# A change to a kernel

A Trainium2 kernel in raw Bass. Each change is traced through the code before it is run; then its result is given, and at the end why.

## The inputs

From the reference program:

~~~python
D_MODEL = 1024
BATCH = 1
SEQ = 256
DEPTH = 2
N_MIXERS = 2
N_POOL_GROUPS = 4
POOL_GROUP = D_MODEL // N_POOL_GROUPS
POOL_WINDOWS = (2, 4, 8, 16)
N_HEADS = 16
QK_NOPE = 64
QK_ROPE = 32
V_HEAD = 64
Q_LORA = D_MODEL // 4
KV_LORA = D_MODEL // 8
ROPE_THETA = 10000.0
D_FF = 11 * D_MODEL // 4
Q_BLOCK = 128
EPS = 1e-6
N_MOD = 9
N_POOL_LAYERS = (DEPTH + 1) // 2
N_MLA_LAYERS = DEPTH // 2
ATTN_SCALE = (QK_NOPE + QK_ROPE) ** -0.5
DEPTH_2 = 1
N_HEADS_A = 8
N_KV_HEADS_A = 2
HEAD_DIM_A = 64
IDX_HEADS = 8
IDX_DIM = 64
TOPK_MAX = 256
CONV_CH = 512
CONV_WIDTH = 31
N_MEM = 256
MEM_HEADS = 4
MEM_HEAD_DIM = 128
N_BRANCHES = 3
N_GROUPS = 4
EXPERTS_PER_GROUP = 8
N_EXPERTS = N_GROUPS * EXPERTS_PER_GROUP
TOP_K_INNER = 2
D_FF_EXPERT = 256
IN_COLS = sum(SPLIT_SIZES)
_drawn_inputs = setup_inputs
def setup_inputs(seed=0):
    out = dict(first_inputs(seed))
    for name, value in second_inputs(seed + 1).items():
        if name != "x":
            out[name + "_2"] = value
    return out
def setup_inputs(seed=0):
    import zlib
    import numpy as np
    out = dict(_drawn_inputs(seed))
    spreads = {}
    factors = {'pool_b': 2.883,
     'mla_q_norm': 4.269,
     'g_mix_2': 3.305,
     'b_gate_2': 8.0,
     'g_qa_2': 8.0,
     'g_ka_2': 8.0,
     'g_idx_k_2': 5.437,
     'conv_b_2': 8.0,
     'ln_g_2': 15.05,
     'ln_b_2': 37.712,
     'g_mem_2': 8.0,
     'g_qm_2': 8.0,
     'g_km_2': 8.0,
     'b_rg_2': 64.0,
     'b_re_2': 58.167,
     'g_ffn_2': 7.681}
    for name, (base, spread) in spreads.items():
        noise = np.random.default_rng([zlib.crc32(name.encode()), seed]).standard_normal(out[name].shape)
        drawn = base * np.exp(spread * noise) if base else spread * noise
        out[name] = __import__('jax').numpy.asarray(drawn.astype(out[name].dtype))
    for name, factor in factors.items():
        out[name] = (out[name] * factor).astype(out[name].dtype)
    return out
~~~

## The kernel

This version passes the check below. Parts that the changes do not touch are left out, as marked.

~~~python
from contextlib import ExitStack
import numpy as np
import concourse.bass as bass
from concourse import mybir
F32 = mybir.dt.float32
F32R = mybir.dt.float32r
I32 = mybir.dt.int32
AF = mybir.ActivationFunctionType
ALU = mybir.AluOpType
AX_X = mybir.AxisListType.X
P = 128
T = 2
S = 256
D = 1024
KD = D // P
# ... lines 16 to 20 left out
NFF = 11
# ... lines 22 to 30 left out
ADA_ORDER = [(i, j) for i in range(2) for j in range(18)]
ADA_AT, ADA_GAP = {}, {}
_left = ADA_ORDER[4:]
for _i, _s, _n, _g in ((0, 0, 11, 3), (0, 1, 6, 2), (1, 0, 2, 2)):
    for _b in range(_n):
        ADA_AT[(_i, _s, _b if _n > 6 else _b + 2)] = _left.pop(0)
    if _g == 3:
        ADA_POOL = [_left.pop(0) for _ in range(3)]
# ... lines 39 to 46 left out
    def put(self, *name):
        self.n += 1
        if name:
            self.same(*name)
        return 1
# ... lines 52 to 66 left out
class Engine:
    def __init__(self, e, sem, values, end):
        self.e, self.sem, self.values, self.end = e, sem, values, end
        self.top = {}
        self.unit_at = self.chunk_at = self.split_at = 0
        self.later, self.rate, self.after = Later(), 1.5, None
        self.holder = {}
    def wait_ge(self, sem, value):
        if value > self.top.get(sem.name, 0):
            self.e.wait_ge(sem, value)
            self.top[sem.name] = value
    def own(self):
        self.wait_ge(self.sem, self.values.n)
    def frees(self, bank, sem, values, *name):
        self.holder[bank] = (sem, values, name)
# ... lines 82 to 92 left out
    def add(self, step, name=None):
        self.steps.append([step, next(step), name])
# ... lines 95 to 110 left out
def plan(I):
# ... lines 112 to 115 left out
    def block(key, w, c0, n, K=KD):
        for k0 in range(0, K, 4):
            rows(key, w, k0, 4, c0, n)
    def wide(key, w, r0):
        v = w[r0:r0 + 256, :].rearrange("(k p) n -> p k n", p=P)
        chunks.append((key, [(v, 0)], 2, D, True))
    def ada(i, j):
        for k0 in (0, 4):
            rows(("ada", i, j), I["ada_w"][i], k0, 4, j * 512, 512, conv=False)
    def ffn(i, s):
        w = I["ffn_w_in"][i, s].rearrange("(k p) (g n) -> p k g n", p=P, g=2)
        for b in range(NFF):
            for k0 in (0, 4):
                pieces = [(w[:, k0:k0 + 4, g, b * 256:(b + 1) * 256], g * 256) for g in (0, 1)]
                chunks.append((("fi", i, s, b), pieces, 4, 512, True))
            if b:
                wide(("fo", i, s, b - 1), I["ffn_w_out"][i, s], (b - 1) * 256)
# ... lines 133 to 143 stand in the diff
    for a in ADA_GAP[0, 0]:
        ada(*a)
    ffn(0, 1)
    for a in ADA_GAP[0, 1]:
        ada(*a)
    ffn(1, 0)
    for a in ADA_GAP[1, 0]:
        ada(*a)
    block(("mi",), I["mla_w_in"][0], 0, 416)
    ada(*ADA_MLA[0])
# ... lines 154 to 158 left out
    ada(*ADA_MLA[1])
    for k in range(4):
        wide(("mo",), I["mla_w_o"][0], k * 256)
    for a in ADA_MLA[2:]:
        ada(*a)
    ffn(1, 1)
    for c0, n in PROJ:
        block(("pj",), I["w_in_2"][0], c0, n)
    for g in (0, 2, 1):
        for c in range(2):
            block(("gt",), I["w_in_2"][0], GATE0 + g * 1024 + c * 512, 512)
# ... lines 170 to 175 left out
    for _ in range(2):
        for b in range(32):
            block(("mu", b), I["w_up_2"][0, b], 0, 512)
# ... lines 179 to 182 left out
    for m, (key, pieces, kk, n, conv) in enumerate(chunks):
# ... lines 184 to 186 left out
def build(nc, I, out_ap):
    ctx = ExitStack()
    with ctx:
        def sb(name, shape, dt=F32):
            return ctx.enter_context(nc.sbuf_tensor(name, shape, dt))
        def sem(name):
            return ctx.enter_context(nc.semaphore(name))
        pe_done, act_done, dve_done = sem("pe_done"), sem("act_done"), sem("dve_done")
        tp, ta, tv = Values(), Values(), Values()
        PS = ctx.enter_context(nc.psum_tensor("banks", [P, 8, 512], F32))
        PB = [PS[:, i, :] for i in range(8)]
# ... lines 198 to 200 left out
        ident = sb("ident", [P, P])
        x = sb("x", [P, T, D])
        hh = sb("hh", [P, KD, S], F32R)
        hl = sb("hl", [P, KD, S], F32R)
        Gs = sb("Gs", [P, 3, D])
        G = [Gs[:, i, :] for i in range(3)]
# ... lines 207 to 212 left out
        full = sb("full", [P, 2, 512])
        ab = sb("ab", [P, 6, 2, KD])
        ngc = sb("ngc", [P, 96])
        cc = sb("cc", [P, 48])
        sc = sb("sc", [P, KD])
        st = sb("st", [P, 280])
        flag = st[:, 276:278].bitcast(I32)
        comb = Gs[:, 0, 0:64].rearrange("p (t n) -> p t n", t=T)
        AR = sb("arena", [P, ARENA])
# ... lines 222 to 244 left out
        xn = Arena()(T, D)
        xf = xn.rearrange("p a b -> p (a b)")
        XN_END = T * D
# ... lines 248 to 250 left out
        stk0, stk1, stk2 = G[2][0:8, 256:384], G[2][0:96, 0:128], G[2][0:48, 128:256]
        SMALL = (("mla_q_norm", 2), ("mla_kv_norm", 1), ("g_mix_2", 8), ("conv_b_2", 4),
                 ("ln_g_2", 4), ("ln_b_2", 4), ("g_mem_2", 8))
        where, NSMALL = {}, 0
        for nm, n_rows in SMALL:
            where[nm] = NSMALL
            NSMALL += n_rows
        def col(nm, k):
            return cc[:, where[nm] + k:where[nm] + k + 1]
        A = Arena(XN_END)
        hp = A(KD, 272)
# ... lines 262 to 264 left out
        pbb = A(D)
        psb = A(D)
        mrow = zT.rearrange("p (a b) c -> p a (b c)", a=T)
# ... lines 268 to 319 left out
        ysb = A(D)
        xo = A(T, D)
# ... lines 322 to 325 left out
        for u, (m, h, kk, n) in enumerate(units):
# ... lines 327 to 329 left out
        for m, c in enumerate(chunks):
            fills[m % NRAW] += 16 * len(c[1])
            landed.append(fills[m % NRAW])
        def take_unit(eng, key):
            u = eng.unit_at
# ... lines 335 to 337 left out
            eng.unit_at += 1
# ... lines 339 to 346 left out
        def stream(sp, lo, hi):
            for m in range(lo, hi):
                if m >= NRAW:
                    if chunks[m - NRAW][4]:
                        sp.wait_ge(dve_done, tv("lo", unit_of[m - NRAW, 1]))
                    else:
                        sp.wait_ge(pe_done, tp("raw", m - NRAW))
                key, pieces, kk, n, conv = chunks[m]
                slot = raw[m % NRAW][:, 0:kk * n].rearrange("p (k n) -> p k n", n=n)
                for v, c0 in pieces:
                    sp.e.dma_start(slot[:, :, c0:c0 + v.shape[-1]], v).then_inc(ring[m % NRAW], 16)
# ... lines 358 to 363 left out
        def split_high(act, upto):
            while may_split(act, upto):
                u = act.split_at
                m, h, kk, n = units[u]
                w, r = kk * n, u % NUNIT
                act.wait_ge(ring[m % NRAW], landed[m])
                if u >= NUNIT:
                    act.wait_ge(pe_done, tp("used", u - NUNIT))
                act.e.activation(uh[r][:, 0:w], raw[m % NRAW][:, h * w:(h + 1) * w], AF.Copy).then_inc(
                    act_done, ta.put("hi", u))
                act.split_at += 1
        def split_low(dve, upto):
            while may_split(dve, upto):
                u = dve.split_at
                m, h, kk, n = units[u]
                w, r = kk * n, u % NUNIT
                dve.wait_ge(act_done, ta("hi", u))
                dve.e.tensor_tensor(ul[r][:, 0:w], raw[m % NRAW][:, h * w:(h + 1) * w], uh[r][:, 0:w].bitcast(F32),
                                    ALU.subtract).then_inc(dve_done, tv.put("lo", u))
                dve.split_at += 1
# ... lines 384 to 409 left out
        def linear(pe, key, K, lhi, llo, ready, banks, first=True, last=True, mid=None, tiles=T, done=None):
# ... lines 411 to 440 left out
        def loaded(name):
            if name not in L:
                L[name] = sem(f"load_{name}")
            return L[name]
        def skip_raw(eng, key):
            take_raw(eng, key)
        def idle(*weights):
            for w in weights:
                yield w
        def ada_parts_pe(pe, a, b):
            i, j = a
            r = i * 18 + j
            got = [take_raw(pe, ("ada", i, j)) for _ in range(2)]
            pe.wait_ge(loaded("ident"), 16)
            pe.wait_ge(loaded("ada_b"), 16)
            pe.take(b)
            pe.e.matmul(PB[b][0:32, :], ident[0:36, r:r + 1].to_broadcast([36, 32]), adab[0:36, :],
                        start=True, stop=False)
            pe.wait_ge(act_done, ta("sc"))
            for k in range(KD):
                m, w = got[k // 4]
                g = (k + 1) % 4
                pe.wait_ge(ring[m % NRAW], landed[m])
                mm = pe.e.matmul(PB[b][32 * g:32 * g + 32, :], sc[:, k:k + 1].to_broadcast([P, 32]), w[:, k % 4, :],
                                 start=(k < 3), stop=(k >= 4))
                if k % 4 == 3:
                    mm.then_inc(pe_done, tp.put("raw", m))
            tp.same("ada_p", a)
            pe.frees(b, act_done, ta, "ada_c", a)
        def ada_skip(eng, a):
            for _ in range(2):
                skip_raw(eng, ("ada",) + a)
        def ada_copy_act(act, a, b, buf):
            act.wait_ge(pe_done, tp("ada_p", a))
            act.own()
            act.e.activation(buf, PB[b], AF.Copy).then_inc(act_done, ta.put("ada_c", a))
        def ada_total_pe(pe, a, b, buf):
            pe.wait_ge(act_done, ta("ada_c", a))
            pe.wait_ge(loaded("sum4"), 16)
            pe.take(b)
            pe.e.matmul(PB[b], sum4[:, :], buf, start=True, stop=True).then_inc(pe_done, tp.put("ada_t", a))
            pe.frees(b, dve_done, tv, "ada_e", a)
        def ada_end_dve(dve, a, b):
            i, j = a
            s, kind, half = i * 3 + j // 6, (j // 2) % 3, j % 2
            dve.wait_ge(pe_done, tp("ada_t", a))
            if kind == 2:
                g = G[s % 3][:, half * 512:half * 512 + 512]
                dve.wait_ge(loaded(f"G{s}"), 16)
                dve.e.scalar_tensor_tensor(g, PB[b], 1.0, g, ALU.add, ALU.mult).then_inc(
                    dve_done, tv.put("ada_e", a))
                return
            d = full[:, 1, :].rearrange("p (a b) -> p a b", b=P)
            dst = ab[:, s, 1 - kind, half * 4:half * 4 + 4]
            dve.own()
            dve.e.tensor_tensor(d, PB[b].rearrange("p (a b) -> p a b", b=P),
                                ident[:, :].unsqueeze(1).to_broadcast([P, 4, P]), ALU.mult).then_inc(
                dve_done, tv.put())
            dve.own()
            dve.e.tensor_reduce(dst, d, AX_X, ALU.add).then_inc(dve_done, tv.put())
            if kind == 1:
                gc_ = ngc[:, i * 48 + (s % 3) * 16 + half * 4:i * 48 + (s % 3) * 16 + half * 4 + 4]
                dve.own()
                dve.e.scalar_tensor_tensor(dst, dst, 1.0, gc_, ALU.add, ALU.mult).then_inc(dve_done, tv.put())
            tv.same("ada_e", a)
# ... lines 506 to 533 left out
        def rstd_dve(dve, q, dst, ss, n, weight=1.0):
            c = ss.shape[-1]
            v, r, a = st[:, 128:128 + c], st[:, 160:160 + c], st[:, 192:192 + c]
            w = 1.0 / (weight * weight)
            dve.own()
            dve.e.tensor_scalar(v, ss, w / n, w * EPS, ALU.mult, ALU.add).then_inc(dve_done, tv.put("v", q))
            dve.wait_ge(act_done, ta("root", q))
            dve.e.reciprocal(r, r).then_inc(dve_done, tv.put())
            dve.own()
            dve.e.scalar_tensor_tensor(a, r, -0.5, r, ALU.mult, ALU.mult).then_inc(dve_done, tv.put())
            dve.own()
            dve.e.tensor_tensor(a, a, v, ALU.mult).then_inc(dve_done, tv.put())
            dve.own()
            dve.e.scalar_tensor_tensor(dst, a, 1.5, r, ALU.add, ALU.mult).then_inc(dve_done, tv.put("rstd", q))
        def rstd_act(act, q, c):
            act.wait_ge(dve_done, tv("v", q))
            act.e.activation(st[:, 160:160 + c], st[:, 128:128 + c], AF.Sqrt).then_inc(act_done, ta.put("root", q))
        def squares_act(act, dst, src, *name, junk=full[:, :, :].rearrange("p a b -> p (a b)")):
            act.own()
            act.e.activation(junk, src, AF.Square, accum_out=dst).then_inc(act_done, ta.put(*name))
        def diag_act(act, q, wait_x, **kw):
            for t in range(T):
                wait_x(t)
                squares_act(act, st[:, 4 + t:5 + t], x[:, t, :], "xsq", q, t, **kw)
            rstd_act(act, ("diag", q), T)
        def diag_dve(dve, q):
            dve.wait_ge(act_done, ta("xsq", q, 1))
            rstd_dve(dve, ("diag", q), st[:, 6:8], st[:, 4:6], D)
            dve.own()
            for t in range(T):
                dve.e.tensor_scalar(dgx[t], ident[:, :], st[:, 6 + t:7 + t], None, ALU.mult).then_inc(
                    dve_done, tv.put("dg", q, t))
        def turn_pe(pe, q, K, src, ready, bk=(4, 5, 6, 7), diag=False, last=("tl",), by=None):
            ready()
            pe.wait_ge(loaded("ident"), 16)
            for g in range(K // 2):
                b = bk[g % 4]
                pe.take(b)
                for k in range(2):
                    for t in range(T):
# ... lines 574 to 576 left out
                        else:
                            mm = pe.e.transpose(o, src(t, 2 * g + k), ident[:, :])
                mm.then_inc(pe_done, tp.put("T", q, g))
                sem_, values = by or (dve_done, tv)
                pe.frees(b, sem_, values, last[0], q, g)
# ... lines 582 to 590 left out
        def plain_dve(dve, q, K, dst_h, dst_l, bk=(4, 5, 6, 7)):
            for g in range(K // 2):
                dve.wait_ge(act_done, ta("th", q, g))
                dve.e.tensor_tensor(dst_l[:, 2 * g:2 * g + 2, :], bank_parts(bk[g % 4]),
                                    dst_h[:, 2 * g:2 * g + 2, :].bitcast(F32), ALU.subtract).then_inc(
                    dve_done, tv.put("tl", q, g))
        def scaled_act(act, q, K, dst):
            for g in range(K // 2):
# ... lines 599 to 601 left out
                split_high(act, act.unit_at + g + 1)
        def low_dve(dve, q, g, dst_h, dst_l):
            dve.wait_ge(act_done, ta("th", q, g))
            dve.e.tensor_tensor(dst_l[:, 2 * g:2 * g + 2, :], full_parts(g), dst_h[:, 2 * g:2 * g + 2, :].bitcast(F32),
                                ALU.subtract).then_inc(dve_done, tv.put("tl", q, g))
        def scaled_dve(dve, q, K, dst_h, dst_l, scale, bias, bk=(4, 5, 6, 7)):
            for g in range(K // 2):
# ... lines 609 to 617 left out
                split_low(dve, dve.unit_at + g + 1)
            low_dve(dve, q, K // 2 - 1, dst_h, dst_l)
        def parts_ready(pe, q):
            return lambda k: pe.wait_ge(dve_done, tv("tl", q, k // 2))
        def pre_pe(pe, s, gap=()):
# ... lines 623 to 625 left out
            gap_totals_pe(pe, gap)
            turn_pe(pe, s, KD, lambda t, k: x[:, t, k * P:(k + 1) * P], ready, diag=True, last=("tf",))
        def pre_act(act, s, gap=(), first=False):
            act.later.flush()
            if not first:
                diag_act(act, s, lambda t: act.wait_ge(dve_done, tv("x", s - 1, t)))
            gap_copies_act(act, gap)
            scaled_act(act, s, KD, hh)
        def pre_dve(dve, s, gap=(), first=False):
            dve.later.flush()
            if not first:
                diag_dve(dve, s)
            gap_totals_dve(dve, gap)
            scaled_dve(dve, s, KD, hh, hl, lambda k: ab[:, s, 0, k:k + 1], lambda k: ab[:, s, 1, k:k + 1])
        def post_act(act, s, *name):
            act.wait_ge(loaded("sum4"), 16)
            act.e.activation(st[:, 258:259], sum4[:, 0:1], AF.Sqrt).then_inc(act_done, ta.put())
            act.wait_ge(pe_done, tp(*name))
            squares_act(act, st[:, 4:5], ypsum2(0), "sq", s, 0)
            act.wait_ge(dve_done, tv("mul", s, 1))
            squares_act(act, st[:, 5:6], ypsum2(1), "sq", s, 1)
            rstd_act(act, ("post", s), T)
        def post_dve(dve, s, weight, *name):
            dve.wait_ge(pe_done, tp(*name))
            dve.own()
            dve.e.tensor_tensor(xn[:, 1, :], ypsum2(1), G[s % 3], ALU.mult).then_inc(dve_done, tv.put("mul", s, 1))
            dve.wait_ge(act_done, ta("sq", s, 0))
            dve.e.tensor_tensor(xn[:, 0, :], ypsum2(0), G[s % 3], ALU.mult).then_inc(dve_done, tv.put("mul", s, 0))
            dve.wait_ge(act_done, ta("sq", s, 1))
            update_dve(dve, s, weight)
        def update_dve(dve, s, weight):
            rstd_dve(dve, ("post", s), st[:, 6:8], st[:, 4:6], D, weight)
            dve.own()
            for t in range(T):
                dve.e.scalar_tensor_tensor(x[:, t, :], xn[:, t, :], st[:, 6 + t:7 + t], x[:, t, :], ALU.mult,
                                           ALU.add).then_inc(dve_done, tv.put("x", s, t))
        def y_frees(pe, *name):
            for t in range(T):
                for b in YB[t]:
                    pe.frees(b, dve_done, tv, *name)
        def ffn_pe(pe, q, nb, up, down, ready, between):
            def spread(b):
                pe.wait_ge(dve_done, tv("ug", q, b, 1))
                pe.take(6)
                for f in range(2):
                    for t in range(T):
                        mm = pe.e.transpose(PB[6][:, f * S + t * P:f * S + (t + 1) * P],
                                            ug[b % 2][:, t, f * P:(f + 1) * P], ident[:, :])
                mm.then_inc(pe_done, tp.put("gT", q, b))
                pe.frees(6, dve_done, tv, "gl", q, b)
            def outp(b):
                n = b % 2
                linear(pe, down(b), 2, lambda k, t: gT_h[n][:, k, t * P:(t + 1) * P],
                       lambda k, t: gT_l[n][:, k, t * P:(t + 1) * P],
                       lambda k: pe.wait_ge(dve_done, tv("gl", q, b)), YB, first=(b == 0), last=(b == nb - 1),
                       done=("out", q, b))
            for b in range(nb):
                linear(pe, up(b), KD, lh, ll, ready, [[AB[0]], [AB[1]]],
                       mid=(lambda b=b: spread(b - 1)) if b else None, done=("h", q, b))
                for t in range(T):
                    pe.frees(AB[t], dve_done, tv, "ug", q, b, t)
                if b:
                    outp(b - 1)
                between(b)
            spread(nb - 1)
            outp(nb - 1)
        def ffn_act(act, q, nb, up, down, between):
# ... lines 693 to 698 left out
            for b in range(nb):
# ... lines 700 to 703 left out
                for t in range(T):
                    act.e.activation(sg[:, t, :], PB[AB[t]][:, 0:256], AF.Silu).then_inc(
# ... lines 706 to 708 left out
                between(b)
            spread(nb - 1)
            units_act(act, down(nb - 1), 2)
        def ffn_dve(dve, q, nb, up, down, between, combine=False):
# ... lines 713 to 718 left out
            for b in range(nb):
# ... lines 720 to 731 left out
                    units_dve(dve, down(b - 1), 2)
                between(b)
            spread(nb - 1)
            units_dve(dve, down(nb - 1), 2)
        def up_key(i, s):
            return lambda b: ("fi", i, s, b)
        def down_key(i, s):
# ... lines 739 to 755 stand in the diff
                    act.wait_ge(dve_done, tv("tl", q, 3))
# ... lines 757 to 772 stand in the diff
        def gap_parts_pe(pe, pieces):
            for n, a in enumerate(pieces):
                ada_parts_pe(pe, a, 6 + n)
        def gap_skip(eng, pieces):
            for a in pieces:
                ada_skip(eng, a)
        START_BUFS = [full[:, 0, :]] + wide_bufs
        x_junk = AR[:, XN_END + 2 * D:XN_END + 3 * D]
        def start_pe(pe):
            pe.wait_ge(loaded("ident"), 16)
            pe.wait_ge(loaded("c"), 16)
            pe.e.transpose(PB[7][:, 0:8], stk0, ident[0:8, 0:8]).then_inc(pe_done, tp.put("cT"))
# ... lines 785 to 875 stand in the diff
                if g == 2:
                    for n, a in enumerate(ADA_POOL):
                        ada_total_pe(pe, a, POOL_BANKS[n], wide_bufs[n])
                for t in range(T):
                    b, c0 = YB[t][g // 2], (g % 2) * 256
                    if g % 2 == 0:
                        pe.take(b)
# ... lines 883 to 886 left out
                    for k in range(2):
                        mm = pe.e.matmul(PB[b][:, c0:c0 + 256], zT[:, 2 * g + k, t * P:(t + 1) * P], w[:, 2 * g + k, :],
                                         start=False, stop=(k == 1))
            mm.then_inc(pe_done, tp.put("raw", m))
            tp.same("pool")
            for t in range(T):
                for h in range(2):
# ... lines 894 to 899 stand in the diff
            skip_raw(act, ("pw",))
            gap_skip(act, ADA_GAP[0, 0])
            act.wait_ge(loaded("sum4"), 16)
            act.e.activation(st[:, 258:259], sum4[:, 0:1], AF.Sqrt).then_inc(act_done, ta.put())
            for t in range(T):
                act.wait_ge(dve_done, tv("yp", t, 1))
# ... lines 906 to 911 stand in the diff
                for k in range(2):
                    kk = 2 * g + k
                    dve.e.tensor_scalar(hp[:, kk, 8:264], bank_parts(g)[:, k, :], ab[:, 1, 0, kk:kk + 1],
                                        ab[:, 1, 1, kk:kk + 1], ALU.mult, ALU.add).then_inc(dve_done, tv.put())
                tv.same("tf", 1, g)
            for a in ADA_POOL:
                ada_skip(dve, a)
            skip_raw(dve, ("pw",))
            dve.wait_ge(loaded("pool"), 48)
            for g in range(4):
                src, n = hp[:, 2 * g:2 * g + 2, :], 272
# ... lines 923 to 936 left out
                dve.e.tensor_tensor(z, z, hp[:, 2 * g:2 * g + 2, 8:264], ALU.subtract).then_inc(
                    dve_done, tv.put("z", g))
                if g == 2:
                    for n, a in enumerate(ADA_POOL):
                        ada_end_dve(dve, a, POOL_BANKS[n])
# ... lines 942 to 966 left out
        class Heads:
            def __init__(self, q, nh, hd, vd, q_row, k_row, kshare, v_row, o_row, scale, pr, pT, masked=False):
# ... lines 969 to 972 left out
                self.m2 = [st[:, 96:98], st[:, 98:100]]
                self.sums, self.rs = st[:, 64:64 + 2 * nh], st[:, 224:224 + 2 * nh]
        def heads_pe(pe, A, ready):
            q, hd, vd = A.q, A.hd, A.vd
            def zero(h):
                ready()
                pe.take(6)
                for t in range(T):
                    pe.e.transpose(PB[6][0:hd, t * P:(t + 1) * P], A.q_row(h, t), ident[:, :])
                for t in range(T):
                    mm = pe.e.transpose(PB[6][0:hd, S + t * P:S + (t + 1) * P], A.k_row(h // A.kshare, t), ident[:, :])
                mm.then_inc(pe_done, tp.put("qkT", q, h))
                pe.frees(6, act_done, ta, "qk", q, h)
            def one(h):
# ... lines 987 to 993 left out
                if A.masked:
                    pe.frees(b, dve_done, tv, "sm", q, h)
                else:
                    pe.frees(b, act_done, ta, "exp", q, h)
            def two(h):
# ... lines 999 to 1001 left out
                for c in range(2):
                    for t in range(T):
                        mm = pe.e.transpose(PB[7][:, c * S + t * P:c * S + (t + 1) * P],
                                            A.pr[i][:, t * S + c * P:t * S + (c + 1) * P], ident[:, :])
                mm.then_inc(pe_done, tp.put("prT", q, h))
                pe.frees(7, act_done, ta, "pT", q, h)
# ... lines 1008 to 1028 left out
            for t in range(T):
                for hb in range((A.nh * vd + 511) // 512):
                    pe.frees(YB[t][hb], dve_done, tv, "o", q, t, hb)
# ... lines 1032 to 1099 left out
        def mla_pe(pe):
            pre_pe(pe, 4, ADA_GAP[1, 0])
            linear(pe, ("mi",), KD, lh, ll, parts_ready(pe, 4), [[AB[0]], [AB[1]]], done=("lat",))
            for t in range(T):
                pe.frees(AB[t], dve_done, tv, "lat", t)
            ada_parts_pe(pe, ADA_MLA[0], 1)
            pe.wait_ge(dve_done, tv("latn", 1))
            for k in range(3):
                b = 6 if k < 2 else 7
                pe.take(b)
                for t in range(T):
                    mm = pe.e.transpose(PB[b][:, (k % 2) * S + t * P:(k % 2) * S + (t + 1) * P],
                                        lat[:, t, k * P:(k + 1) * P], ident[:, :])
                mm.then_inc(pe_done, tp.put("latT", k))
                pe.frees(b, dve_done, tv, "cT", k)
            pe.wait_ge(dve_done, tv("cT", 2))
            for n, nm in enumerate(("mla_w_uk", "mla_w_uv")):
                m, w = take_raw(pe, (nm,))
                pe.wait_ge(ring[m % NRAW], landed[m])
                for t in range(T):
                    for c in range(2):
# ... lines 1121 to 1127 left out
                        else:
                            mm.then_inc(pe_done, tp.put("kv", n, t, c))
# ... lines 1130 to 1157 left out
        def mla_act(act):
# ... lines 1159 to 1161 left out
            for t in range(T):
                act.wait_ge(dve_done, tv("lat", t))
                for c, (a, n) in enumerate(LAT):
                    squares_act(act, st[:, 10 + 2 * c + t:11 + 2 * c + t], lat[:, t, a:a + n], "latsq", t, c,
                                junk=full[:, 1, 0:n])
# ... lines 1167 to 1169 left out
            for n, nm in enumerate(("mla_w_uk", "mla_w_uv")):
                skip_raw(act, (nm,))
                for t in range(T):
                    for c in range(2):
                        src = PB[YB[t][c]]
                        act.wait_ge(pe_done, tp("kv", n, t, c))
# ... lines 1176 to 1180 left out
                        kc.then_inc(act_done, ta.put("kv", n, t, c))
# ... lines 1182 to 1198 left out
        def mla_dve(dve):
# ... lines 1200 to 1214 left out
            for k in range(3):
                b = 6 if k < 2 else 7
                dve.wait_ge(pe_done, tp("latT", k))
                dve.e.tensor_scalar(cqT[:, k, :] if k < 2 else ckT, PB[b][:, (k % 2) * S:(k % 2) * S + S],
                                    col("mla_q_norm", k) if k < 2 else col("mla_kv_norm", 0), None,
                                    ALU.mult).then_inc(dve_done, tv.put("cT", k))
            for nm in ("mla_w_uk", "mla_w_uv"):
                skip_raw(dve, (nm,))
            dve.wait_ge(loaded("rope16"), 16)
# ... lines 1224 to 1280 left out
        def norm_dve(dve, q, ready):
# ... lines 1282 to 1293 left out
            for t in range(T):
# ... lines 1295 to 1298 left out
                for a, n, g in gains:
                    yield n * hd * 1.1e-3
                    dve.wait_ge(loaded("gains"), 16 * 5)
# ... lines 1302 to 1304 left out
        def rope_steps_dve(dve, key, a, n, ready):
            for t in range(T):
                yield n * 0.22
                dve.wait_ge(loaded("rope32"), 16)
# ... lines 1309 to 1365 left out
        def index_dve(dve):
# ... lines 1367 to 1382 left out
            dve.wait_ge(loaded("cap"), 16)
# ... lines 1384 to 1419 left out
        def taps_act(act, taps, n):
            for i, (k, j) in taps.some(n):
# ... lines 1422 to 1424 left out
                act.e.activation(dg[i % 8], ident[:, :], AF.Copy, scale=cw[:, k, j:j + 1]).then_inc(
# ... lines 1426 to 1435 left out
        def gates_pe(pe, g, c):
            j = 2 * g + c
            pe.wait_ge(loaded("b_gate"), 16)
# ... lines 1439 to 1470 left out
        def mix_pe(pe):
            turn_pe(pe, "mix", KD, lambda t, k: x[:, t, k * P:(k + 1) * P], lambda: pe.wait_ge(dve_done, tv("dg", "mix", 1)),
                    diag=True, last=("tf",))
            def conv_turn():
                pe.wait_ge(loaded("conv_w"), 16)
# ... lines 1476 to 1539 left out
        def mix_act(act):
            diag_act(act, "mix", lambda t: act.wait_ge(dve_done, tv("x", 5, t)))
# ... lines 1542 to 1613 left out
        def mix_dve(dve):
# ... lines 1615 to 1657 left out
            for t in range(T):
# ... lines 1659 to 1663 left out
                dve.e.tensor_copy(st[:, 50 + t:51 + t], s2[:, 1:2]).then_inc(dve_done, tv.put())
# ... lines 1665 to 1699 left out
        def route_pe(pe):
# ... lines 1701 to 1712 left out
            pe.wait_ge(loaded("moe"), 16 * 7)
# ... lines 1714 to 1752 left out
        def route_dve(dve):
# ... lines 1754 to 1756 left out
            dve.wait_ge(loaded("g_ffn"), 16)
# ... lines 1758 to 1763 left out
            dve.wait_ge(loaded("moe"), 16 * 7)
# ... lines 1765 to 1851 left out
        def gather_pe(pe, g, q, b=7):
# ... lines 1853 to 1859 left out
            pe.frees(b, dve_done, tv, "low", g, q)
# ... lines 1861 to 1892 left out
        def scatter_pe(pe, g, t, h, b=7):
# ... lines 1894 to 1897 left out
            pe.frees(b, dve_done, tv, "xo", g, t, h)
# ... lines 1899 to 1926 left out
        def experts_pe(pe):
            def spread(b):
# ... lines 1929 to 1931 left out
                for f in range(2):
                    mm = pe.e.transpose(PB[6][:, f * P:(f + 1) * P], upart[i][:, f * P:(f + 1) * P], ident[:, :])
                mm.then_inc(pe_done, tp.put("ueT", b))
                pe.frees(6, dve_done, tv, "uel", b)
            def outp(b):
                i, g = b % 2, b // 8
                bk = 2 * (g % 2)
                linear(pe, ("md", b), 2, lambda k, t: gT_h[i][:, k, 0:P], lambda k, t: gT_l[i][:, k, 0:P],
                       lambda k: pe.wait_ge(dve_done, tv("uel", b)), [[bk, bk + 1]], first=(b % 8 == 0),
                       last=(b % 8 == 7), tiles=1, done=("down", b))
                if b % 8 == 7:
                    for c in range(2):
                        pe.frees(bk + c, act_done, ta, "ysb", g)
# ... lines 1945 to 1947 left out
            for b in range(32):
# ... lines 1949 to 1956 left out
                pe.frees(AB[i], dve_done, tv, "ue", b)
# ... lines 1958 to 1965 left out
        def experts_act(act):
# ... lines 1967 to 1977 left out
            for b in range(32):
# ... lines 1979 to 1987 left out
                act.e.activation(sg[:, i, :], PB[AB[i]][:, 0:256], AF.Silu).then_inc(act_done, ta.put("se", b))
# ... lines 1989 to 2037 left out
        def dense_pe(pe):
            dense_start(pe)
            ffn_pe(pe, "dense", 32, mu_key, md_key, lambda k: pe.wait_ge(dve_done, tv("dense")), nothing)
        def dense_act(act):
            dense_start(act)
            act.e.activation(hh[:, :, :], hf, AF.Copy).then_inc(act_done, ta.put("dense"))
            ffn_act(act, "dense", 32, mu_key, md_key, nothing)
        def dense_dve(dve):
# ... lines 2046 to 2049 left out
            ffn_dve(dve, "dense", 32, mu_key, md_key, nothing, combine=True)
            dve.wait_ge(pe_done, tp("out", "dense", 31))
            for t in range(T):
                dve.e.tensor_tensor(x[:, t, :], x[:, t, :], ypsum2(t), ALU.add).then_inc(
                    dve_done, tv.put("x", "dense", t))
        def too_many(eng):
            eng.wait_ge(dve_done, tv("flag"))
            return eng.e.value_load(flag[0:1, 0:1], min_val=0, max_val=1) == 1
# ... lines 2058 to 2065 stand in the diff
            sub_ffn_pe(pe, 1, 0, gap=ADA_GAP[0, 1])
            gap_parts_pe(pe, ADA_GAP[1, 0])
            mla_pe(pe)
            sub_ffn_pe(pe, 1, 1, gap=ADA_MLA[2:])
            mix_pe(pe)
            route_pe(pe)
            experts_pe(pe)
            with pe.e.If(too_many(pe)):
                dense_pe(pe)
            assert pe.chunk_at == len(chunks)
# ... lines 2076 to 2086 stand in the diff
            post_act(act, 2, "out", 2, NFF - 1)
            sub_ffn_act(act, 1, 0, gap=ADA_GAP[0, 1])
            gap_skip(act, ADA_GAP[1, 0])
            post_act(act, 3, "out", 3, NFF - 1)
            mla_act(act)
            sub_ffn_act(act, 1, 1, gap=ADA_MLA[2:])
            post_act(act, 5, "out", 5, NFF - 1)
            mix_act(act)
            route_act(act)
            experts_act(act)
            with act.e.If(too_many(act)):
                dense_act(act)
# ... lines 2099 to 2106 stand in the diff
            post_dve(dve, 2, 0.5, "out", 2, NFF - 1)
            sub_ffn_dve(dve, 1, 0, gap=ADA_GAP[0, 1])
            gap_skip(dve, ADA_GAP[1, 0])
            post_dve(dve, 3, 0.5, "out", 3, NFF - 1)
            mla_dve(dve)
            sub_ffn_dve(dve, 1, 1, gap=ADA_MLA[2:])
            post_dve(dve, 5, 0.5, "out", 5, NFF - 1)
# ... lines 2114 to 2118 left out
        def gpsimd(e):
            pool = Engine(e, None, None, 0)
            def load(name, dst, src):
                pool.e.dma_start(dst, src).then_inc(loaded(name), 16)
            def gate_norm(s):
                load(f"G{s}", G[s % 3], I["norm_g"][s // 3, 2 * (s % 3) + 1:2 * (s % 3) + 2, :].to_broadcast([P, D]))
            for nm, rows in SMALL:
                load("small", stk2[where[nm]:where[nm] + rows, :], I[nm].rearrange("a (k p) -> (a k) p", p=P))
            gate_norm(0)
            gate_norm(1)
            load("pool", rc, I["rc_c"].rearrange("g n -> (g n)").unsqueeze(0).to_broadcast([P, 4 * S])
                 .rearrange("p (g n) -> p g n", n=S))
            load("pool", pbb[0:1, :], I["pool_b"].rearrange("a g n -> a (g n)"))
# ... lines 2132 to 2138 stand in the diff
            pool.wait_ge(dve_done, tv("x", 3, 1))
            load("rope16", ropeC, I["rope16_c"].rearrange("p (a t d) -> p a t d", a=2, t=2))
            pool.wait_ge(dve_done, tv("x", 5, 1))
            for i, nm in enumerate(("g_qa_2", "g_ka_2", "g_idx_k_2")):
                load("gains", gqk[:, i:i + 1, :], I[nm].unsqueeze(0).to_broadcast([P, 1, 64]))
            for i, nm in enumerate(("g_qm_2", "g_km_2")):
                load("gains", gqm[:, i, :], I[nm].to_broadcast([P, 128]))
            load("rope32", rp32, I["rope32_c"].rearrange("p (a t d) -> p a t d", a=2, t=2))
            load("cap", mask, I["cap_c"].rearrange("p (t n) -> p t n", n=S))
            load("b_gate", adab[0:6, :], I["b_gate_2"].rearrange("a (j n) -> (a j) n", n=512))
            pool.wait_ge(pe_done, tp("T", "mix", 3))
            load("conv_w", cwr, I["conv_w_2"][0].rearrange("j a n -> j (a n)"))
# ... lines 2151 to 2153 left out
            load("g_ffn", grow, I["g_ffn_2"].to_broadcast([P, D]))
            pool.wait_ge(dve_done, tv("x", 6, 1))
            load("moe", wr[:, :, 0:4], I["w_rg_2"][0].rearrange("(k p) n -> p k n", p=P))
            load("moe", wr[:, :, 4:36], I["w_re_2"][0].rearrange("(k p) n -> p k n", p=P))
            load("moe", rbias[:, 0:4], I["b_rg_2"].to_broadcast([P, 4]))
            load("moe", rbias[:, 4:36], I["b_re_2"].to_broadcast([P, 32]))
            load("moe", tie, I["tie_c"].to_broadcast([P, 8]))
            load("moe", tri, I["tri_c"].rearrange("p (a b) -> p a b", b=P))
# ... lines 2162 to 2167 stand in the diff
            sp.e.dma_start(sum4[:, :], I["sum4_c"]).then_inc(loaded("sum4"), 16)
            stream(sp, 0, main_chunks)
            for t in range(T):
                sp.wait_ge(dve_done, tv("xo", 3, t, 1))
                sp.e.dma_start(out_ap[0, t * P:(t + 1) * P, :], xo[:, t, :]).then_inc(loaded("out"), 16)
            sp.wait_ge(loaded("out"), 32)
            with sp.e.If(too_many(sp)):
                dense_start(sp)
                stream(sp, main_chunks, len(chunks))
                for t in range(T):
                    sp.wait_ge(dve_done, tv("x", "dense", t))
                    sp.e.dma_start(out_ap[0, t * P:(t + 1) * P, :], x[:, t, :]).then_inc(loaded("out"), 16)
                sp.wait_ge(loaded("out"), 64)
# ... lines 2181 to 2184 left out
        block = ctx.enter_context(nc.Block())
        block.tensor(tensor)
        block.scalar(scalar)
        block.vector(vector)
        block.gpsimd(gpsimd)
        block.sync(sync)
_INS = ["x", "c", "ada_w", "ada_b", "norm_g", "ffn_w_in", "ffn_w_out", "pool_w", "pool_b", "pool_scale",
        "mla_w_in", "mla_q_norm", "mla_kv_norm", "mla_w_uq", "mla_w_uk", "mla_w_uv", "mla_w_o", "mem_2",
        "g_mix_2", "w_in_2", "b_gate_2", "g_qa_2", "g_ka_2", "g_idx_k_2", "conv_w_2", "conv_b_2", "ln_g_2",
        "ln_b_2", "g_mem_2", "w_mem_kv_2", "g_qm_2", "g_km_2", "w_br_a_2", "w_br_b_2", "w_br_m_2", "w_o_2",
# ... lines 2195 to 2217 left out
def kernel(**inputs):
# ... lines 2219 to 2229 left out
    out = nc.dram_tensor("out_0", (1, S, D), F32, kind="ExternalOutput").ap()
# ... lines 2231 to 2233 left out
~~~

## The check

Each version is built for the chip and then run in the instruction-level simulator with its race detector on. The run must end, and the outputs must be finite and agree with the reference within bounds. A version can fail by a data race, a semaphore race, a deadlock, NaN or inf, wrong values, a read of memory that it has not written, or a refusal by the build. The simulator fills memory that was never written with NaN and refuses most reads of bytes that still belong to an earlier tile. The race detector takes semaphore waits and drains, with what follows from them, as order. Queue order serves between TensorE's matmuls and transposes, except in the row-tile case below; on another engine it does not order a compute instruction's write after an earlier compute instruction's read, whatever the distance. It also counts as data races, when nothing orders them, two engines on one PSUM bank and 32-partition quadrant, reads included; two matmuls from different row tiles of one tiling mode into one bank and quadrant; and two Pool instructions in which different Q7 cores both read or both write the same 16 partitions, the cores being counted from each operand's start partition. A wait on an engine's compute instruction covers its earlier compute instructions. Most reads of SBUF or PSUM bytes last written under another tensor's name are refused, padding included.

## Change 1, to the kernel above

~~~diff
--- before.py
+++ after.py
@@ -133,11 +133,12 @@
             if (i, s, b) in ADA_AT:
                 ada(*ADA_AT[i, s, b])
         wide(("fo", i, s, NFF - 1), I["ffn_w_out"][i, s], (NFF - 1) * 256)
-    for a in ADA_ORDER[:4]:
+    block(("kv",), I["w_mem_kv_2"][0], 0, 512)
+    ada(*ADA_ORDER[0])
+    block(("kv",), I["w_mem_kv_2"][0], 512, 512)
+    for a in ADA_ORDER[1:4]:
         ada(*a)
     ffn(0, 0)
-    for b in range(2):
-        block(("kv",), I["w_mem_kv_2"][0], b * 512, 512)
     for a in ADA_POOL:
         ada(*a)
     chunks.append((("pw",), [(I["pool_w"][0].rearrange("g (k p) n -> p (g k) n", p=P), 0)], 8, 256, False))
@@ -739,17 +740,16 @@
             return lambda b: ("fo", i, s, b)
         def nothing(b):
             return None
-        def sub_ffn_pe(pe, i, s, gap=(), between=nothing):
+        def sub_ffn_pe(pe, i, s, gap=()):
             q = i * 3 + 2 * s
             def side(b):
                 if (i, s, b) in ADA_AT:
                     ada_pe(pe, ADA_AT[i, s, b])
-                between(b)
             pre_pe(pe, q, gap)
             ffn_pe(pe, q, NFF, up_key(i, s), down_key(i, s), parts_ready(pe, q), side)
             y_frees(pe, "x", q, 0)
             pe.later.flush()
-        def sub_ffn_act(act, i, s, gap=(), between=nothing, first=False):
+        def sub_ffn_act(act, i, s, gap=(), first=False):
             q = i * 3 + 2 * s
             def side(b):
                 if (i, s, b) in ADA_AT:
@@ -757,16 +757,14 @@
                     if b and (i, s, b - 1) in ADA_AT:
                         act.wait_ge(pe_done, tp("ada_t", ADA_AT[i, s, b - 1]))
                     ada_act(act, ADA_AT[i, s, b])
-                between(b)
             pre_act(act, q, gap, first)
             ffn_act(act, q, NFF, up_key(i, s), down_key(i, s), side)
             act.later.flush()
-        def sub_ffn_dve(dve, i, s, gap=(), between=nothing, first=False):
+        def sub_ffn_dve(dve, i, s, gap=(), first=False):
             q = i * 3 + 2 * s
             def side(b):
                 if (i, s, b) in ADA_AT:
                     ada_dve(dve, ADA_AT[i, s, b])
-                between(b)
             pre_dve(dve, q, gap, first)
             ffn_dve(dve, q, NFF, up_key(i, s), down_key(i, s), side)
             dve.later.flush()
@@ -785,91 +783,79 @@
             pe.wait_ge(loaded("norm_g"), 16)
             pe.e.transpose(PB[6][:, 0:96], stk1, ident[0:96, 0:96]).then_inc(pe_done, tp.put("ngT"))
             pe.frees(6, dve_done, tv, "ngc")
-            for n, a in enumerate(ADA_ORDER[:4]):
-                ada_parts_pe(pe, a, n)
-            for n, a in enumerate(ADA_ORDER[:4]):
-                ada_total_pe(pe, a, n, START_BUFS[n])
             pe.wait_ge(loaded("small"), 16 * len(SMALL))
-            pe.e.transpose(PB[7][:, 0:NSMALL], stk2[0:NSMALL, :], ident[0:NSMALL, 0:NSMALL]).then_inc(
+            pe.e.transpose(PB[5][:, 0:NSMALL], stk2[0:NSMALL, :], ident[0:NSMALL, 0:NSMALL]).then_inc(
                 pe_done, tp.put("smallT"))
-            pe.frees(7, dve_done, tv, "cc")
-        def start_act(act):
-            act.wait_ge(pe_done, tp("cT"))
-            act.e.activation(sc[:, :], PB[7][:, 0:8], AF.Silu).then_inc(act_done, ta.put("sc"))
-            diag_act(act, 0, lambda t: act.wait_ge(loaded(f"x{t}"), 16), junk=x_junk)
-            for n, a in enumerate(ADA_ORDER[:4]):
-                ada_skip(act, a)
-                ada_copy_act(act, a, n, START_BUFS[n])
-            split_high(act, 1)
-        def start_dve(dve):
-            dve.wait_ge(pe_done, tp("ngT"))
-            dve.e.tensor_copy(ngc[:, :], PB[6][:, 0:96]).then_inc(dve_done, tv.put("ngc"))
-            dve.wait_ge(loaded("ident"), 16)
-            diag_dve(dve, 0)
-            for n, a in enumerate(ADA_ORDER[:4]):
-                ada_skip(dve, a)
-                ada_end_dve(dve, a, n)
-            split_low(dve, 1)
-            dve.wait_ge(pe_done, tp("smallT"))
-            dve.e.tensor_copy(cc[:, 0:NSMALL], PB[7][:, 0:NSMALL]).then_inc(dve_done, tv.put("cc"))
-            dve.e.memset(hp[:, :, 0:8], 0.0).then_inc(dve_done, tv.put())
-            dve.e.memset(hp[:, :, 264:272], 0.0).then_inc(dve_done, tv.put())
-        def mem_norm_act(act):
-            yield 0.5
-            act.wait_ge(loaded("mem"), 16)
-            squares_act(act, st[:, 8:9], mrow[:, 0, :], junk=hp[:, 0:4, 8:264])
-            yield 0.5
-            squares_act(act, st[:, 9:10], mrow[:, 1, :], "memsq", junk=hp[:, 0:4, 8:264])
-            yield 1.0
-            rstd_act(act, "mem", T)
-            yield 0.7
-            yield 0.7
-        def mem_norm_dve(dve):
-            yield 0.5
-            yield 0.5
-            yield 1.0
-            dve.wait_ge(act_done, ta("memsq"))
-            rstd_dve(dve, "mem", st[:, 10:12], st[:, 8:10], D)
-            for t in range(T):
-                yield 0.7
-                dve.own()
-                dve.e.tensor_scalar(mrow[:, t, :], mrow[:, t, :], st[:, 10 + t:11 + t], None, ALU.mult).then_inc(
-                    dve_done, tv.put("mem", t))
-        MEM_STEPS = (0.5, 0.5, 1.0, 0.7, 0.7)
-        def kv_pe(pe):
+            pe.frees(5, dve_done, tv, "cc")
+            pe.frees(7, act_done, ta, "sc")
             turn_pe(pe, "mem", KD, lambda t, k: mrow[:, t, k * P:(k + 1) * P],
                     lambda: pe.wait_ge(dve_done, tv("mem", 1)), last=("tf",))
             ready = parts_ready(pe, "mem")
             linear(pe, ("kv",), KD, lh, ll, ready, [[4], [5]], done=("k",))
+            ada_parts_pe(pe, ADA_ORDER[0], 0)
             linear(pe, ("kv",), KD, lh, ll, ready, [[6], [7]], done=("v",))
             for t in range(T):
                 pe.frees(4 + t, act_done, ta, "k", t)
                 pe.frees(6 + t, act_done, ta, "v", t)
-        def kv_act(act):
+            for n in (1, 2, 3):
+                ada_parts_pe(pe, ADA_ORDER[n], n)
+            for n, a in enumerate(ADA_ORDER[:4]):
+                ada_total_pe(pe, a, n, START_BUFS[n])
+        def start_act(act):
+            act.wait_ge(pe_done, tp("cT"))
+            act.e.activation(sc[:, :], PB[7][:, 0:8], AF.Silu).then_inc(act_done, ta.put("sc"))
+            act.wait_ge(loaded("mem"), 16)
+            for t in range(T):
+                act.e.dma_start(x[:, t, :], I["x"][0, t * P:(t + 1) * P, :]).then_inc(loaded(f"x{t}"), 16)
+            for t in range(T):
+                squares_act(act, st[:, 8 + t:9 + t], mrow[:, t, :], "memsq", t, junk=hp[:, 0:4, 8:264])
+            rstd_act(act, "mem", T)
             scaled_act(act, "mem", KD, hh)
-            act.wait_ge(dve_done, tv("tl", "mem", 3))
-            post_act(act, 0, "out", 0, NFF - 1)
-            diag_act(act, 1, lambda t: act.wait_ge(dve_done, tv("x", 0, t)))
             units_act(act, ("kv",), KD)
             act.wait_ge(pe_done, tp("k"))
             for t in range(T):
                 act.e.activation(KM[:, t, :], PB[4 + t], AF.Copy).then_inc(act_done, ta.put("k", t))
+            ada_skip(act, ADA_ORDER[0])
+            ada_copy_act(act, ADA_ORDER[0], 0, START_BUFS[0])
             units_act(act, ("kv",), KD)
+            diag_act(act, 0, lambda t: act.wait_ge(loaded(f"x{t}"), 16), junk=x_junk)
             act.wait_ge(pe_done, tp("v"))
             for t in range(T):
                 act.e.activation(VM[:, t, :], PB[6 + t], AF.Copy).then_inc(act_done, ta.put("v", t))
-        def kv_dve(dve):
+            for n in (1, 2, 3):
+                ada_skip(act, ADA_ORDER[n])
+                ada_copy_act(act, ADA_ORDER[n], n, START_BUFS[n])
+            split_high(act, act.unit_at + 1)
+        def start_dve(dve):
+            dve.wait_ge(pe_done, tp("ngT"))
+            dve.e.tensor_copy(ngc[:, :], PB[6][:, 0:96]).then_inc(dve_done, tv.put("ngc"))
+            dve.wait_ge(pe_done, tp("smallT"))
+            dve.e.tensor_copy(cc[:, 0:NSMALL], PB[5][:, 0:NSMALL]).then_inc(dve_done, tv.put("cc"))
+            dve.wait_ge(act_done, ta("memsq", 1))
+            rstd_dve(dve, "mem", st[:, 10:12], st[:, 8:10], D)
+            dve.own()
+            for t in range(T):
+                dve.e.tensor_scalar(mrow[:, t, :], mrow[:, t, :], st[:, 10 + t:11 + t], None, ALU.mult).then_inc(
+                    dve_done, tv.put("mem", t))
             scaled_dve(dve, "mem", KD, hh, hl, lambda k: col("g_mem_2", k), lambda k: 0.0)
-            post_dve(dve, 0, 0.5, "out", 0, NFF - 1)
-            diag_dve(dve, 1)
             units_dve(dve, ("kv",), KD)
+            ada_skip(dve, ADA_ORDER[0])
             units_dve(dve, ("kv",), KD)
+            dve.wait_ge(loaded("ident"), 16)
+            diag_dve(dve, 0)
+            dve.e.memset(hp[:, :, 0:8], 0.0).then_inc(dve_done, tv.put())
+            dve.e.memset(hp[:, :, 264:272], 0.0).then_inc(dve_done, tv.put())
+            for a in ADA_ORDER[1:4]:
+                ada_skip(dve, a)
+            for n, a in enumerate(ADA_ORDER[:4]):
+                ada_end_dve(dve, a, n)
+            split_low(dve, dve.unit_at + 1)
         POOL_BANKS = (4, 5, 7)
         def pool_pe(pe):
+            for n, a in enumerate(ADA_POOL):
+                ada_parts_pe(pe, a, POOL_BANKS[n])
             turn_pe(pe, 1, KD, lambda t, k: x[:, t, k * P:(k + 1) * P], lambda: pe.wait_ge(dve_done, tv("dg", 1, 1)),
                     bk=(0, 1, 2, 3), diag=True, last=("tf",))
-            for n, a in enumerate(ADA_POOL):
-                ada_parts_pe(pe, a, POOL_BANKS[n])
             m, w = take_raw(pe, ("pw",))
             pe.wait_ge(loaded("pool"), 48)
             for g in range(4):
@@ -894,6 +880,8 @@
                     pe.frees(YB[t][h], dve_done, tv, "yp", t, h)
             gap_parts_pe(pe, ADA_GAP[0, 0])
         def pool_act(act):
+            post_act(act, 0, "out", 0, NFF - 1)
+            diag_act(act, 1, lambda t: act.wait_ge(dve_done, tv("x", 0, t)))
             for n, a in enumerate(ADA_POOL):
                 ada_skip(act, a)
                 ada_copy_act(act, a, POOL_BANKS[n], wide_bufs[n])
@@ -906,6 +894,8 @@
                 squares_act(act, st[:, 4 + t:5 + t], xn[:, t, :], "sq", 1, t)
             rstd_act(act, ("post", 1), T)
         def pool_dve(dve):
+            post_dve(dve, 0, 0.5, "out", 0, NFF - 1)
+            diag_dve(dve, 1)
             for g in range(4):
                 dve.wait_ge(pe_done, tp("T", 1, g))
                 dve.own()
@@ -2058,8 +2048,7 @@
         def tensor(e):
             pe = Engine(e, pe_done, tp, main_units)
             start_pe(pe)
-            sub_ffn_pe(pe, 0, 0, between=lambda b: pe.later.add(idle(*MEM_STEPS)) if b == 5 else None)
-            kv_pe(pe)
+            sub_ffn_pe(pe, 0, 0)
             pool_pe(pe)
             sub_ffn_pe(pe, 0, 1, gap=ADA_GAP[0, 0])
             gap_parts_pe(pe, ADA_GAP[0, 1])
@@ -2076,11 +2065,8 @@
         def scalar(e):
             act = Engine(e, act_done, ta, main_units)
             act.e.dma_start(stk1, I["norm_g"].rearrange("i m (k p) -> (i m k) p", p=P)).then_inc(loaded("norm_g"), 16)
-            for t in range(T):
-                act.e.dma_start(x[:, t, :], I["x"][0, t * P:(t + 1) * P, :]).then_inc(loaded(f"x{t}"), 16)
             start_act(act)
-            sub_ffn_act(act, 0, 0, between=lambda b: act.later.add(mem_norm_act(act)) if b == 5 else None, first=True)
-            kv_act(act)
+            sub_ffn_act(act, 0, 0, first=True)
             pool_act(act)
             sub_ffn_act(act, 0, 1, gap=ADA_GAP[0, 0])
             gap_skip(act, ADA_GAP[0, 1])
@@ -2099,8 +2085,7 @@
         def vector(e):
             dve = Engine(e, dve_done, tv, main_units)
             start_dve(dve)
-            sub_ffn_dve(dve, 0, 0, between=lambda b: dve.later.add(mem_norm_dve(dve)) if b == 5 else None, first=True)
-            kv_dve(dve)
+            sub_ffn_dve(dve, 0, 0, first=True)
             pool_dve(dve)
             sub_ffn_dve(dve, 0, 1, gap=ADA_GAP[0, 0])
             gap_skip(dve, ADA_GAP[0, 1])
@@ -2132,7 +2117,6 @@
             load("pool", psb, I["pool_scale"].to_broadcast([P, D]))
             pool.wait_ge(dve_done, tv("cc"))
             gate_norm(2)
-            load("mem", mrow, I["mem_2"][0].rearrange("(t p) n -> p t n", p=P))
             for s in (3, 4, 5):
                 pool.wait_ge(dve_done, tv("x", s - 3, 1))
                 gate_norm(s)
@@ -2162,6 +2146,7 @@
             load("moe", iota, I["iota_c"].to_broadcast([P, P]))
         def sync(e):
             sp = Engine(e, None, None, 0)
+            sp.e.dma_start(mrow, I["mem_2"][0].rearrange("(t p) n -> p t n", p=P)).then_inc(loaded("mem"), 16)
             sp.e.dma_start(stk0, I["c"].rearrange("a (k p) -> (a k) p", p=P)).then_inc(loaded("c"), 16)
             sp.e.dma_start(ident[:, :], I["ident_c"]).then_inc(loaded("ident"), 16)
             sp.e.dma_start(adab[0:36, :], I["ada_b"].rearrange("i (j n) -> (i j) n", n=512)).then_inc(loaded("ada_b"), 16)
~~~

### Trace

1. The hunks, in order.
- `plan`: the two `("kv",)` blocks move to the front, around `ada(0,0)`. This alters chunk and unit indices, `ring`, `landed` and `unit_of`.
- `sub_ffn_pe/act/dve`: the `between` argument is dropped.
- `start_pe`: `smallT` moves from bank 7 to bank 5. `frees(5,"cc")` and `frees(7,"sc")` are added. The mem turn (banks 4-7), the kv linears and the ada parts and totals (banks 0-3) are merged in.
- `start_act`: the x loads come after the `mem` wait. It then runs the mem squares (junk `hp[:, 0:4, 8:264]`, `st[:, 8:10]`), the `KM`/`VM` copies, `diag_act(0)` and the ada copies.
- `start_dve`: it runs the `cc` copy from bank 5, the mem rstd and `scaled_dve("mem")`. The `hp` memsets move after `diag_dve(0)`.
- `pool_pe`: the ada parts (banks 4, 5, 7) come before the turn.
- `pool_act`/`pool_dve`: they receive `post(0)` and `diag(1)`.
- `tensor`/`scalar`/`vector`: the kv calls and the mem-norm steps are removed.
- `gpsimd`/`sync`: the `mem` load moves to the head of the SP queue.

2. Chunk order. The plan is kv (2 chunks), ada(0,0) (2), kv (2), ada(0,1..3) (6), then ffn. PE takes linear kv, ada 0, linear kv, ada 1-3. ACT takes `units_act`, skip 0, `units_act`, skips 1-3, and DVE does the same. `split_high(act, act.unit_at + 1)` replaces the literal 1, which suits kv units now coming first. All three streams match the plan.

3. Banks 5, 6, 7 in the mem turn. With K=8, g=0..3 uses banks 4, 5, 6, 7.
- Bank 5 holds `smallT`, and the g=1 `take(5)` waits for `"cc"`.
- Bank 6 waits for `"ngc"`.
- Bank 7 waits for `"sc"` through the new `frees`.
- The DVE reads bank 6 and then bank 5 while PE writes 5 and ACT reads 7. The bank 6 read follows `"ngT"`, and the bank 5 read follows `"smallT"`.
No two engines share a bank here.

4. Banks 4-7 under the linears. The turn frees each bank on `("tf","mem",g)`. The k linear writes banks 4 and 5, and the v linear writes 6 and 7. The body of `linear` is left out, so its `take` calls are not visible. `ready` waits on `("tl","mem",k//2)` from the same DVE stream. ACT reads banks 4 and 5 after `tp("k")`, while PE writes bank 0 and then 6 and 7. The holders `"k"`/`"v"` are set before `pre_pe(0)` takes banks 4-7 again.

5. `hh`/`hl` reuse. `scaled_act(0)` overwrites `hh`, which the v linear reads. ACT has already passed `act.wait_ge(pe_done, tp("v"))`. DVE writes `hl` after `ada_end_dve` has waited on `"ada_t"`, which PE issues after the v linear on the same counter. Both overwrites are ordered.

6. `full`. `START_BUFS[0]` is `full[:, 0, :]`, and `full_parts` probably stages the mem turn (definition left out). The ACT copy for ada 0 comes after `tp("k")`. The k linear waited for `("tl","mem",3)`, the last DVE read of `full_parts`, so the write follows it. `diag_act(0)` uses `x_junk`, so it does not overwrite the ada 0 copy before `ada_total_pe` reads it.

7. Does `x_junk` overlap `mrow`? `x_junk` covers columns XN_END+2048 to XN_END+3072.
- `A` starts at XN_END, and `hp` takes 8×272 = 2176 columns.
- `mrow` is a view of `zT`, 2048 columns, allocated in lines 262-264, which are left out. An overlap is possible.
- The ACT write comes after `tp("k")`, which follows every transpose of `mrow`, the DVE scale and the DMA. The overlap is therefore ordered.
- The memsets of `hp[:, :, 264:272]` reach column 2176 and touch `x_junk`. They follow `diag_dve(0)`, which waits on `("xsq",0,1)`. They have no `own()`, but earlier DVE instructions do not touch `hp`.
- The mem junk writes (`hp[:, 0:4, 8:264]`) are covered by the `("memsq",1)` wait.

8. Shared `st` columns between the two rstd rounds.
- ACT `rstd_act(diag 0)` writes `st[:,160:162]` after `("v",diag 0)`. DVE issues that after `own()`, so its mem-round reads are complete.
- DVE writes `st[:,128:130]` after its earlier wait on `("root","mem")`.
- The new `own()` precedes the `mrow` scaling, which reads `st[:,10:12]`.
- `col("g_mem_2")` reads `cc`, and `rstd_dve` has run `own()` since that copy.
Each of these closes on a printed line.

9. `wide_bufs` and KM/VM. Their placement is left out. The copies for n=1..3 come after `tp("v")` and `act.own()`, by which time `mrow` is dead. KM/VM now live across ffn(0,0). They already had to survive later FFN blocks, but the printed lines do not show whether the `ada_act` buffers of ffn(0,0) or `x_junk` alias them.

10. Deadlock at the start.
- PE waits for `small`, which GpSimd issues first with no wait.
- ACT waits for `mem`, the first SP DMA.
- The chain is memsq → `v` → root → mem → turn → tf/th/tl.
- The k linear needs splits from ACT and DVE, which come next in both streams.
- ada 0 needs `sc` and raw chunks 2 and 3. Slot reuse waits on `"lo"` of chunks 0 and 1, which are produced earlier.
- `diag_act(0)` waits on ACT for `("v",diag 0)`. DVE reaches it after its second `units_dve`, which needs `"hi"` values ACT has already issued and PE `"used"` values that need nothing later.
- The look-ahead of `units_act` is left out. A look-ahead into the first ffn chunk would need ada 1 consumed, which requires only the v linear, and that linear's units precede it in ring order. DVE's `diag` is not on PE's path until `pre_pe`.
The printed waits form no cycle.

11. `pool_pe`. The ada parts take banks 4, 5 and 7 after the FFN. AB frees on `"ug"`, and bank 7's holder comes from the left-out `ada_pe`, with `pe.later.flush()` done. The turn on banks 0-3 waits on `("x",0,0)` and `("dg",1,1)`. ACT runs post, diag and then the copies. DVE runs post, diag and then waits on T. Besides banks 4, 5 and 7, PE's parts need raw chunks, the last of which waits on the last `fo` chunk's `"lo"`. The order is acyclic. The copies into `wide_bufs` follow `("x",0,t)`.

12. Removed waits. `act.wait_ge(dve_done, tv("tl","mem",3))` guarded the junk write to `full` in `post_act(0)`. Now `post_act` follows `("out",0,10)`, which lies after `("tl",0,3)`. An `ada_end_dve` use of `full[:,1]` during ffn(0,0) could be unordered with that junk write. ada is attached at b=0..10, so the last end step is issued by DVE after `spread(10)`. `sub_ffn_dve` flushes `later` after `spread(10)`. The first `squares_act` waits only on PE `"out"`. For (0,0,10) the piece is index 4+10 = 14, j=14, so kind = 7 % 3 = 1, and it writes and reads `full[:, 1, :]` on DVE.

13. Is that DVE access ordered with ACT's junk write? Before the change, ACT's wait on `("tl","mem",3)` came after DVE's flush and covered it. Now `squares_act(st[:,4:5], ypsum2(0))` writes all of `full` with no DVE wait after the flush. In the other FFNs the ada pieces sit at b=2..7 or b=2..3 and finish early. Cover exists only if the end step precedes `("gl",0,10)` or the last `"lo"`, on which `"out"` depends. The pacing of `Later` and `ada_dve` is left out. The piece is added at `between(10)`, and only `spread` and one two-step `units_dve` follow it. The end step needs PE parts, the ACT copy and the PE total first, so it most likely falls at or near the flush. The junk write also covers `full[:,0,:]`, a likely `ada_act` buffer that the PE total reads.

14. Weighing. The start phase closes on printed lines. The open access is ACT's junk write to `full` in the moved `post_act(0)` against the last ada piece of ffn(0,0), because its former guard was deleted. No printed line replaces that guard. Unprinted pacing could still close it. The forecast is a data race.

Verdict before the run: it fails with a data race (chance of passing: 40 in 100).

### Result

The version failed with a data race.

~~~text
RaceCondition: Single-core race (core 0)
WRITE(full) without proper synchronization with prior op READ(full) which is DVE instruction #179, but this WRITE is only synchronized with DVE instructions through #177.
Prior Instruction I-13780 : DVE TensorReduce wait:S[dve_done]>=178 out=[dt.float32@ab_set+32:[[96, 128], [1, 4]]] in=[dt.float32@full_set+512:[[1024, 128], [128, 4], [1, 128]]] op=AluOpType.add axis=AxisListType.X  update:S[dve_done]++1
Current Instruction I-10669 : ACT Activation wait:S[act_done]>=142 out=[dt.float32@full_set:[[1024, 128], [1, 1024]], dt.float32@st_set+4:[[280, 128], [1, 1]]] in=[dt.float32@banks_set:[[4096, 128], [1, 1024]], 0, 1, 0] func=ActivationFunctionType.Square  update:S[act_done]++1
~~~

## Trying a fix

Steps 12 to 14 found it. `ab_set+32` and `full_set+512` name piece (0, 14): its reduce is DVE #179, while ACT's Square over `full` is ordered only through #177. ACT must wait for `"ada_e"` of `ADA_AT[0, 0, 10]`, replacing the deleted `("tl","mem",3)` guard.

~~~diff
--- before.py
+++ after.py
@@ -881,4 +881,5 @@
             gap_parts_pe(pe, ADA_GAP[0, 0])
         def pool_act(act):
+            act.wait_ge(dve_done, tv("ada_e", ADA_AT[0, 0, 10]))
             post_act(act, 0, "out", 0, NFF - 1)
             diag_act(act, 1, lambda t: act.wait_ge(dve_done, tv("x", 0, t)))
~~~

`"ada_e"` names the last DVE instruction of the piece, past #179, and itself follows the PE total, so earlier uses of both halves of `full` are covered. All three engines flush `later` before their pool functions, and ACT's copy precedes the new wait, so no cycle is expected. The remaining risk is a second race in the moved start or pool code, whose arena aliases are left out. Chance of passing: 82 in 100.

The patched version passed the check.

The run confirms that waiting for `"ada_e"` of `ADA_AT[0, 0, 10]` closes the race and leaves no deadlock; the patched version was not run on a chip. The patch cures the fault. It orders `post_act(0)` after the last ada step on DVE, as the deleted wait did before the change. That "ACT's copy precedes the new wait" and that `"ada_e"` covers `full[:, 0, :]` rest on the left-out body of `ada_act`. No other printed place needs the same wait.

## Why change 1 failed

The rule is in the message: a write needs a semaphore order after another engine's earlier read. Before the change, the wait on `("tl","mem",3)` gave it, since `kv_dve` ran after `dve.later.flush()`. A chip would be exposed too (not run). The Trainium skill, "Trainium Architecture — The Big Picture", says engines synchronize only through semaphores. Squares landing in `d` before the reduce reads it would corrupt `ab`.

The trace in hindsight. Steps 12 and 13 decided it, by the real cause. One phrase in step 12 is false: "waits only on PE `"out"`". The write also follows `loaded("sum4")` and `act.own()`, which do not cover the reduce either.

The result settles step 13's doubt about pacing: the reduce is not covered by `"out"`. Its second suspicion, `full[:,0,:]` against the PE total, was a guess. The patched version closes it, since `"ada_e"` follows `"ada_t"`.

Step 1 is false where it says that the `hp` memsets move after `diag_dve(0)`: they already followed it, and the change moves them ahead of the `ada_end_dve` calls. Step 10 is false where it says that DVE's `diag` is not on PE's path until `pre_pe`: `ada_total_pe` for n = 1 to 3 in `start_pe` waits on `"ada_c"`, and ACT issues those copies after `diag_act(act, 0, ...)`, whose `rstd_act` waits on `tv("v", ("diag", 0))`. Steps 4, 6, 7, 9, 10 and 11 rested on left-out lines, so step 14 is false where it says that the start phase closes on printed lines. The patched version leaves that code unchanged and passes in the simulator.

To carry over. When a block is moved and a wait in front of it is deleted, list every access that the wait covered by counter order, not only the one it names. Include default junk outputs such as `full`, and check them against deferred steps of other engines that are flushed at the end of the previous loop.
